# A change to a kernel

A Trainium2 kernel in Tile. Each change is traced through the code before it is run; then its result is given, and at the end why.

## The inputs

From the reference program:

~~~python
D_MODEL = 1024
BATCH = 1
SEQ = 1024
DEPTH = 1
DEC_BATCH = 1
DEC_SEQ = 512
PAST_LEN = 128
D_RNN = D_MODEL
RG_BLOCKS = 16
RG_BW = D_RNN // RG_BLOCKS
RG_C = 8.0
CONV_W = 4
CONV_LEFT = 2
HEAD_DIM = 64
HEADS_PER_GROUP = 8
ATT_GROUPS = ((128, 1), (512, 4), (2048, 16))
N_GROUPS = len(ATT_GROUPS)
ATT_W = N_GROUPS * HEADS_PER_GROUP * HEAD_DIM
ATT_OUT = HEADS_PER_GROUP * HEAD_DIM
ATT_BLOCK = 64
ROT_DIM = HEAD_DIM // 4
ROPE_THETA = 500000.0
D_FF = ((-(-8 * D_MODEL // 3) + 255) // 256) * 256
N_MOD = 6
EPS = 1e-6
NEG_INF = -1e30
IN_SPLITS = (D_RNN, 2 * D_RNN, 2 * D_RNN + ATT_W, 2 * D_RNN + 2 * ATT_W, 2 * D_RNN + 3 * ATT_W)
IN_COLS = 2 * D_RNN + 3 * ATT_W + 2 * D_MODEL
kernel_name = 'griffin_dilated_window_adaln_encoder'
_drawn_inputs = setup_inputs
def setup_inputs(seed: int = 0) -> dict:
    key = jax.random.key(seed)
    ks = jax.random.split(key, 24)
    def nrm(k, shape, s):
        return jax.random.normal(k, shape, jnp.float32) * s
    a0 = jax.random.uniform(ks[15], (DEPTH, 2, D_RNN), jnp.float32, minval=0.9, maxval=0.999)
    return {
        'x_prompt': nrm(ks[0], (BATCH, SEQ, D_MODEL), 1.0),
        'x_sample': nrm(ks[1], (DEC_BATCH, DEC_SEQ, D_MODEL), 1.0),
        'c_prompt': nrm(ks[2], (BATCH, D_MODEL), 1.0),
        'c_sample': nrm(ks[3], (DEC_BATCH, D_MODEL), 1.0),
        'w_ada': nrm(ks[4], (DEPTH, D_MODEL, N_MOD * D_MODEL), 0.5 * D_MODEL ** -0.5),
        'b_ada': nrm(ks[5], (DEPTH, N_MOD * D_MODEL), 0.01),
        'norm1_g': 1.0 + nrm(ks[6], (DEPTH, D_MODEL), 0.02),
        'w_in': nrm(ks[7], (DEPTH, D_MODEL, IN_COLS), D_MODEL ** -0.5),
        'conv_w': nrm(ks[8], (DEPTH, CONV_W, D_RNN), CONV_W ** -0.5),
        'conv_b': nrm(ks[9], (DEPTH, D_RNN), 0.01),
        'rg_wa': nrm(ks[10], (DEPTH, 2, RG_BLOCKS, RG_BW, RG_BW), RG_BW ** -0.5),
        'rg_ba': nrm(ks[11], (DEPTH, 2, RG_BLOCKS, RG_BW), 0.01),
        'rg_wx': nrm(ks[12], (DEPTH, 2, RG_BLOCKS, RG_BW, RG_BW), RG_BW ** -0.5),
        'rg_bx': nrm(ks[13], (DEPTH, 2, RG_BLOCKS, RG_BW), 0.01),
        'rg_lambda': jnp.log(a0) - jnp.log1p(-a0),
        'w_br_rnn': nrm(ks[16], (DEPTH, D_RNN, D_MODEL), D_RNN ** -0.5),
        'w_br_attn': nrm(ks[17], (DEPTH, ATT_OUT, D_MODEL), ATT_OUT ** -0.5),
        'w_out': nrm(ks[18], (DEPTH, D_MODEL, D_MODEL), D_MODEL ** -0.5),
        'norm2_g': 1.0 + nrm(ks[19], (DEPTH, D_MODEL), 0.02),
        'w_ffn_in': nrm(ks[20], (DEPTH, D_MODEL, 2 * D_FF), D_MODEL ** -0.5),
        'w_ffn_out': nrm(ks[21], (DEPTH, D_FF, D_MODEL), D_FF ** -0.5),
        'final_g': 1.0 + nrm(ks[22], (D_MODEL,), 0.02),
    }
def setup_inputs(seed=0):
    import zlib
    import numpy as np
    out = dict(_drawn_inputs(seed))
    spreads = {}
    factors = {'b_ada': 4.696,
     'norm1_g': 8.0,
     'conv_b': 8.0,
     'rg_ba': 41.61,
     'rg_bx': 37.085,
     'norm2_g': 8.0,
     'final_g': 8.057}
    for name, (base, spread) in spreads.items():
        noise = np.random.default_rng([zlib.crc32(name.encode()), seed]).standard_normal(out[name].shape)
        drawn = base * np.exp(spread * noise) if base else spread * noise
        out[name] = __import__('jax').numpy.asarray(drawn.astype(out[name].dtype))
    for name, factor in factors.items():
        out[name] = (out[name] * factor).astype(out[name].dtype)
    return out
~~~

## The kernel

This version passes the check below. Parts that the changes do not touch are left out, as marked.

~~~python
from collections import deque
from contextlib import ExitStack
import numpy as np
import concourse.bass as bass
import concourse.tile as tile
from concourse import mybir
from concourse._compat import with_exitstack
F32 = mybir.dt.float32
F32R = mybir.dt.float32r
BF16 = mybir.dt.bfloat16
AF = mybir.ActivationFunctionType
ALU = mybir.AluOpType
PSUM = bass.MemoryType.PSUM
P = 128
D = 1024
KD = 8
SEQS = ((0, 1024), (1024, 512))
T = 1536
NCH = 3
# ... lines 20 to 25 stand in the diff
FILL, NR, NA = (2, 5), 3, 3
SHUF = list(range(8, 16)) + list(range(8)) + list(range(16, 32))
def att_plan(g):
    d = DILS[g]
    blocks, tiles = [], []
    if g == 2:
        for i in range(NT):
            blocks.append((P * i, P))
            tiles.append((P * i, P, 256 if i < 8 else 384, [(i, 0, P)]))
        return blocks, tiles
    for base, n in SEQS:
        L = n // d
        for r in range(d):
            b = base + r * L
            if L == P:
                blocks.append((b, P))
                tiles.append((b, P, 64, [(len(blocks) - 1, 0, P)]))
                continue
            edges = [0] + list(range(64, L, P)) + [L]
            first = len(blocks)
            for a, e in zip(edges[:-1], edges[1:]):
                blocks.append((b + a, e - a))
            for i in range(L // P):
                lo, hi = max(0, P * i - 64), min(L, P * i + 192)
                use = []
                for m in (first + i, first + i + 1):
                    o, w = blocks[m]
                    use.append((m, o - b - lo, w))
                tiles.append((b + lo, hi - lo, 64 if i == 0 else 0, use))
    return blocks, tiles
@with_exitstack
def encoder_kernel(
    ctx: ExitStack, tc: tile.TileContext,
    x, cT, c, w_ada1, w_ada2, b_ada1, vecs, final_g, w_in, w_bra, w_brb, w_out, w_fi, w_fo, gw,
    rope, mask, ident, y_prompt, y_sample, dbg=None, manual=True,
):
    nc = tc.nc
    v, s, g_, pe, sp = nc.vector, nc.scalar, nc.gpsimd, nc.tensor, nc.sync
    def dram(name, shape):
        if dbg is not None and name in dbg:
            return dbg[name]
        return tc.dram_tile(shape, F32, name=name)
    od = [dram(f"od{g}", [T, 4, P]) for g in range(3)]
    statd = dram("statd", [3, T, 16])
    rnnd = dram("rnnd", [KD, P, T])
    gated = dram("gated", [16, P, T])
# ... lines 72 to 77 stand in the diff
    const = ctx.enter_context(tc.tile_pool(name="const", bufs=1))
    act1 = ctx.enter_context(tc.tile_pool(name="act1", bufs=6))
    wts = ctx.enter_context(tc.tile_pool(name="wts", bufs=2))
    tmp = ctx.enter_context(tc.tile_pool(name="tmp", bufs=2))
    psm = ctx.enter_context(tc.tile_pool(name="psm", bufs=4, space=PSUM))
    pss = ctx.enter_context(tc.tile_pool(name="pss", bufs=4, space=PSUM))
    def mmb():
        return psm.tile([P, CH], F32, tag="mm", name="mm")
    def sdb():
        return pss.tile([P, CH], F32, tag="sd", name="sd")
    idt = const.tile([P, P], F32, name="idt")
    vec = const.tile([P, 144], F32, name="vec")
    AB = const.tile([P, 4, 2, KD], F32, name="AB")
    mod = const.tile([P, 4, 2, KD], F32, name="mod")
    st = const.tile([P, 64], F32, name="st")
    side = deque()
    debt = [0.0]
    def drive(gen, rate=1.0):
        for _ in gen:
            debt[0] += rate
            while debt[0] >= 1.0:
                debt[0] -= 1.0
                if side:
                    side.popleft()()
    def drain():
        while side:
            side.popleft()()
    class Stream:
        def __init__(self, srcs, pool=wts, shape=(P, KD, P), raw="raw", hi="hi", lo="lo", rb=None):
            self.srcs, self.pool, self.shape = srcs, pool, list(shape)
            self.tags, self.rb = (raw, hi, lo), rb
            self.raws, self.parts = {}, {}
            self.nl = self.ns = 0
        def load(self, n):
            while self.nl < min(n, len(self.srcs)):
                t = self.pool.tile(self.shape, F32, tag=self.tags[0], bufs=self.rb, name="wraw")
                sp.dma_start(out=t, in_=self.srcs[self.nl])
                self.raws[self.nl] = t
                self.nl += 1
        def split(self, n, eng=v):
            self.load(n)
            while self.ns < min(n, len(self.srcs)):
                t = self.raws.pop(self.ns)
                hi = self.pool.tile(self.shape, F32R, tag=self.tags[1], name="whi")
                lo = self.pool.tile(self.shape, F32R, tag=self.tags[2], name="wlo")
                split(t, hi, lo, eng)
                self.parts[self.ns] = (hi, lo)
                self.ns += 1
        def get(self, i):
            self.load(i + 1)
            self.split(i + 1)
            return self.parts.pop(i)
        def ahead(self, i):
            self.load(i + 2)
            self.split(i + 2)
            self.load(i + 3)
    def split(t, hi, lo, eng=v):
        s.copy(out=hi, in_=t)
        eng.tensor_tensor(out=lo, in0=t, in1=hi.bitcast(F32), op=ALU.subtract)
    def mm3(ps, w, xs, nk, k0=0, first=True, last=True):
        hi, lo = w
        xh, xl = xs
        for k in range(k0, nk):
            a = first and k == 0
            z = last and k == nk - 1
            pe.matmul(ps, lhsT=hi(k), rhs=xh(k), start=a, stop=False)
            pe.matmul(ps, lhsT=hi(k), rhs=xl(k), start=False, stop=False)
            pe.matmul(ps, lhsT=lo(k), rhs=xh(k), start=False, stop=z)
    def rstd(dst, ss, n):
        a = st[:, 32:32 + n]
        b = st[:, 40:40 + n]
        v.tensor_scalar(out=a, in0=ss, scalar1=1.0 / D, scalar2=EPS, op0=ALU.mult, op1=ALU.add)
        s.sqrt(out=b, in_=a)
        v.reciprocal(out=dst, in_=b)
        v.tensor_tensor(out=b, in0=dst, in1=dst, op=ALU.mult)
        v.tensor_tensor(out=b, in0=b, in1=a, op=ALU.mult)
        v.tensor_scalar(out=b, in0=b, scalar1=-0.5, scalar2=1.5, op0=ALU.mult, op1=ALU.add)
        v.tensor_tensor(out=dst, in0=dst, in1=b, op=ALU.mult)
# ... lines 156 to 161 stand in the diff
        zorder += [j, 8 + j]
        if j in FILL:
            zorder.append(mgs.pop(0))
    zorder += mgs[:NR]
    for g in range(3):
        for j in range(4):
            zorder += [16 + 4 * g + j, 28 + 4 * g + j, 40 + 4 * g + j]
    zorder += mgs[NR:]
    zs = Stream([w_in[i].rearrange("p (k m) -> p k m", k=KD) for i in zorder])
    p0s = ctx.enter_context(ExitStack())
    p0 = p0s.enter_context(tc.tile_pool(reuse_waits="tile", name="p0", bufs=1))
    ct = p0.tile([P, KD, 2], F32, name="ct")
    cb = p0.tile([P, 2, D], F32, name="cb")
    sp.dma_start(out=ct, in_=cT)
    sp.dma_start(out=cb, in_=c.partition_broadcast(P))
    s.activation(out=ct, in_=ct, func=AF.Silu)
    s.activation(out=cb, in_=cb, func=AF.Silu)
    xt = []
    def loadx(t):
        a = p0.tile([P, D], F32, tag="x", bufs=8, name="xt")
        sp.dma_start(out=a, in_=x[t * P:(t + 1) * P, :])
        xt.append(a)
    def norm_sq(t):
        jk = tmp.tile([P, D], BF16, tag="t2", name="jk")
# ... lines 186 to 196 left out
    def ada_load(hf):
        b1[hf] = p0.tile([2, CH], F32, tag="b1", name="b1")
        sp.dma_start(out=b1[hf], in_=b_ada1[:, hf * CH:(hf + 1) * CH])
# ... lines 200 to 211 left out
        jk = tmp.tile([P, D], BF16, tag="t2", name="jk")
# ... lines 213 to 217 left out
    def ada_done(hf):
# ... lines 219 to 225 left out
        g1 = vec[:, kr].unsqueeze(1).to_broadcast([P, 2, 4])
        v.scalar_tensor_tensor(out=AB[:, 0, :, kr], in0=m1, scalar=1.0, in1=g1, op0=ALU.add, op1=ALU.mult)
    def h_tiles():
        h.append(tuple(act1.tile([P, KD, CH], F32R, tag="a", name=nm) for nm in ("hh", "hl")))
    def h_tr(cc, k):
        ps = sdb()
# ... lines 232 to 234 left out
    def h_ev(cc, k, ps):
        hh, hl = h[cc]
        q = 0 if cc < 2 else 1
        tt = p0.tile([P, CH], F32, tag="ht", bufs=3, name="ht")
# ... lines 239 to 272 left out
    def zgroup(w, cc, xs=None, nk=KD):
        hh, hl = xs if xs is not None else h[cc]
        hi, lo = w
        ps = mmb()
        W = (lambda k: hi[:, k], lambda k: lo[:, k])
        X = (lambda k: hh[:, k], lambda k: hl[:, k])
        half = nk // 2
        mm3(ps, W, X, half, last=False)
        yield None
        mm3(ps, W, X, nk, k0=half, first=False)
        yield ps
# ... lines 284 to 288 left out
        for cc in range(NCH):
# ... lines 290 to 346 left out
        def f(ps, cc):
            t = tmp.tile([P, CH], F32, tag="t2", name="gs")
            s.activation(out=t, in_=ps, func=AF.Sigmoid)
            g_.dma_start(out=gated[i, :, cc * CH:(cc + 1) * CH], in_=t)
# ... lines 351 to 358 left out
    with ExitStack() as sc:
        pr = sc.enter_context(tc.tile_pool(reuse_waits="tile", name="pr", bufs=1))
# ... lines 361 to 382 left out
        def big(nm, dt=F32):
            return pr.tile([P, T], dt, tag="r", bufs=11, name=nm)
        def xr_evac(xp):
            def f(ps, cc):
                o = 2 + cc * CH if cc < 2 else 1028
                s.copy(out=xp[:, o:o + CH], in_=ps)
            return f
        def gr_evac(gg):
            def f(ps, cc):
                s.copy(out=gg[:, cc * CH:(cc + 1) * CH], in_=ps)
            return f
        gparts = []
        zero = tmp.tile([P, 4, P], F32, tag="t2", name="zero")
        v.memset(zero, 0.0)
        for i in range(1):
            gparts.append([pr.tile([P, 4, P], F32R, name=f"g{nm}{i}") for nm in ("hi", "lo")])
# ... lines 399 to 438 left out
                def f():
                    r, i = R[f"r{dd}"], R[f"i{dd}"]
                    a0 = R[f"a{dd}"] = big("a0")
                    s.activation(out=a0, in_=r, func=AF.Exp, scale=kk[:, 1, dd, j:j + 1])
                    s.activation(out=r, in_=r, func=AF.Tanh, scale=kk[:, 2, dd, j:j + 1])
                    g_.tensor_tensor(out=i, in0=i, in1=R["xc"], op=ALU.mult)
                    v.scalar_tensor_tensor(out=r, in0=a0, scalar=1.0, in1=r, op0=ALU.add, op1=ALU.mult)
                    v.tensor_scalar(out=a0, in0=r, scalar1=-1.0, scalar2=1.0, op0=ALU.mult, op1=ALU.add)
                    v.scalar_tensor_tensor(out=r, in0=a0, scalar=1.0, in1=r, op0=ALU.add, op1=ALU.mult)
# ... lines 448 to 452 left out
                def f():
                    r, i, a0 = R[f"r{dd}"], R[f"i{dd}"], R[f"a{dd}"]
                    v.tensor_tensor(out=i, in0=i, in1=r, op=ALU.mult)
                    for b0, n in SEQS:
                        a_, u_, o_ = a0[:, b0:b0 + n], i[:, b0:b0 + n], r[:, b0:b0 + n]
                        if dd:
                            a_, u_, o_ = a_[:, ::-1], u_[:, ::-1], o_[:, ::-1]
                        v.tensor_tensor_scan(out=o_, data0=a_, data1=u_, initial=0.0, op0=ALU.mult, op1=ALU.add)
# ... lines 461 to 498 left out
        for _ in range(NR):
            drive(mg_tile())
        drain()
    with ExitStack() as sc:
        pa = sc.enter_context(tc.tile_pool(reuse_waits="tile", name="pa", bufs=2))
        rp = pa.tile([P, 2, T], F32, name="rp", bufs=1)
        mk = pa.tile([P, 512], F32, name="mk", bufs=1)
        sp.dma_start(out=rp, in_=rope)
        sp.dma_start(out=mk, in_=mask)
# ... lines 508 to 514 left out
        def rope_evac(dst, d, scale):
            def f(ps, cc):
                t1 = pa.tile([P, CH], F32, tag="t1", name="t1")
                sh = pa.tile([P, CH], F32, tag="sh", name="sh")
                cols = slice(cc * CH, (cc + 1) * CH)
                v.scalar_tensor_tensor(out=t1, in0=ps, scalar=scale, in1=rp[:, 0, cols], op0=ALU.mult, op1=ALU.mult)
                v.stream_shuffle(sh, ps, SHUF)
                v.scalar_tensor_tensor(out=sh, in0=sh, scalar=scale, in1=rp[:, 1, cols], op0=ALU.mult, op1=ALU.mult)
                v.tensor_tensor(out=fold(dst, cc, d), in0=unf(t1, d), in1=unf(sh, d), op=ALU.add)
            return f
        def v_evac(dst, d):
            def f(ps, cc):
                s.copy(out=fold(dst, cc, d), in_=unf(ps, d))
            return f
        def att_side(g, j, qf, kf, vf, sg):
# ... lines 530 to 536 left out
                def f():
                    ps = sdb()
                    n0 = order[lo]
                    w = blocks[n0][1]
                    for n in range(lo, hi):
                        o, w = blocks[order[n]]
                        pe.transpose(ps[:w, (n - lo) * P:(n - lo + 1) * P], vf[:, o:o + w], idt)
                    s.copy(out=vt[:w, lo:hi, :], in_=ps[:w, :(hi - lo) * P].rearrange("p (n m) -> p n m", m=P))
# ... lines 545 to 550 left out
            def stA(i):
                def f():
                    ks, n, mc, use = tiles[i]
                    tt = i % 4
# ... lines 555 to 563 left out
                    for e in range(2):
                        v.tensor_tensor_reduce(out=sm[:, e, :n], in0=ps[e][:, :n], in1=mk[:, mc:mc + n],
                                               scale=1.0, scalar=BIG, op0=ALU.add, op1=ALU.min,
                                               accum_out=sg[:, i, 4 * j + e:4 * j + e + 1])
                    for e in range(2):
                        s.activation(out=sm[:, e, :n], in_=sm[:, e, :n], func=AF.Exp, scale=-1.0,
                                     bias=sg[:, i, 4 * j + e:4 * j + e + 1], accum_out=sg[:, i, 4 * j + 2 + e:4 * j + 3 + e])
# ... lines 571 to 588 left out
            def stC(i):
                def f():
                    use = tiles[i][3]
                    pt, ot = S.pop(i)
                    tt = i % 4
# ... lines 594 to 620 left out
        for g in range(3):
            sg = pa.tile([P, NT, 16], F32, tag="sg", bufs=2, name="sg")
# ... lines 623 to 630 left out
        for _ in range(NA):
            drive(mg_tile())
        drain()
    a2 = ctx.enter_context(ExitStack())
    act2 = a2.enter_context(tc.tile_pool(reuse_waits="tile", name="act2", bufs=4))
    def big2(nm, shape, dt=F32R):
        return act2.tile(shape, dt, tag="b", name=nm)
    att = []
    rnn = []
    def ada_slots(sl, first, last):
        def start():
            sp.dma_start(out=sl[:, 0:2, :], in_=c.partition_broadcast(P))
            s.activation(out=sl[:, 0:2, :], in_=sl[:, 0:2, :], func=AF.Silu)
            load(8 * first)
            load(8 * first + 1)
        def load(n):
            sp.dma_start(out=sl[:, 2 + n % 2, :], in_=w_ada2[8 + n])
        def ttr(n, q):
            def f():
                jk = tmp.tile([P, D], BF16, tag="t2", name="jk")
                v.tensor_tensor_reduce(out=jk, in0=sl[:, 2 + n % 2, :], in1=sl[:, q, :], scale=1.0, scalar=0.0,
                                       op0=ALU.mult, op1=ALU.add, accum_out=mod[:, n // 8, q, n % 8:n % 8 + 1])
                if q and n + 2 < 8 * last:
                    load(n + 2)
            return f
        def bias():
            bb = vec[:, 112:144].rearrange("p (a k) -> p a k", k=KD)
            for q in range(2):
                v.tensor_tensor(out=mod[:, first:last, q], in0=mod[:, first:last, q], in1=bb[:, first:last], op=ALU.add)
        return [start] + [ttr(n, q) for n in range(8 * first, 8 * last) for q in range(2)] + [bias]
    def gate_rows(i, m):
        ps = sdb()
        pe.transpose(ps[:16, :P], mod[:, m].rearrange("p a k -> p (a k)"), idt)
        gt = tmp.tile([16, P], F32, tag="t2", name="gt")
        s.copy(out=gt, in_=ps[:16, :P])
        g_.dma_start(out=gtd[i].rearrange("q (k p) -> (q k) p", p=P), in_=gt)
    def ada_second():
        def done():
# ... lines 669 to 675 stand in the diff
            S = {}
            ring = big2("ring", [P, 4096], F32)
            def tok(a, g, t):
                d = DILS[g]
                src, tt = (a[0:1024], t) if t < 8 else (a[1024:T], t - 8)
                n = P // d
                return src.rearrange("(r l) m -> l r m", r=d)[tt * n:(tt + 1) * n]
            def load(t):
                o3 = ring[:, (t % 2) * 1536:(t % 2 + 1) * 1536].rearrange("p (g m) -> p g m", g=3)
                for g in range(3):
                    sp.dma_start(out=o3[:, g], in_=tok(od[g].rearrange("t j m -> t (j m)"), g, t))
                S[t] = o3
            s3 = pc.tile([P, 3, NT, 16], F32, name="s3", bufs=1)
            w3 = pc.tile([P, 3, NT, 8], F32, name="w3", bufs=1)
            u3 = pc.tile([P, NT, 8], F32, name="u3", bufs=1)
            u4 = pc.tile([P, NT, 8], F32, name="u4", bufs=1)
            def weights():
                for g in range(3):
                    for t in range(NT):
                        sp.dma_start(out=s3[:, g, t, :], in_=tok(statd[g], g, t))
# ... lines 696 to 723 left out
            def tr(t):
# ... lines 725 to 731 left out
                cols = slice((t % 4) * P, (t % 4 + 1) * P)
                ps3 = ps.rearrange("p (j m) -> p j m", j=4)
                hi = att[cc][:, 0, :, cols]
# ... lines 735 to 741 left out
            for i in range(NT + 2):
                def f(i=i):
                    if i >= 2:
                        tr(i - 2)
                    if i < NT:
                        work(i)
                        if i + 2 < NT:
                            load(i + 2)
                side.append(f)
        comb()
        while mgi[0] < 14:
            drive(mg_tile(), 0.8)
        drain()
    with ExitStack() as sc:
        def rnn_load(cc):
            rh = act1.tile([P, KD, CH], F32R, tag="a", name="rh")
            rl = act1.tile([P, KD, CH], F32R, tag="a", name="rl")
            rnn.append((rh, rl))
            def f(k):
                a = wts.tile([P, 2, CH], F32, tag="raw", name="rraw")
                sp.dma_start(out=a, in_=rnnd[k:k + 2, :, cc * CH:(cc + 1) * CH].rearrange("k p n -> p k n"))
                split(a, rh[:, k:k + 2], rl[:, k:k + 2])
            for k in range(0, KD, 2):
# ... lines 765 to 771 stand in the diff
        glist = [(j + e, cc) for j in range(0, KD, 2) for cc in range(NCH) for e in range(2)]
        def gload(n):
            if n < KD * NCH:
                j, cc = glist[n]
                r = []
                for e in range(2):
                    t = pb.tile([P, CH], F32, tag=f"g{e}", bufs=2, name="gt")
                    g_.dma_start(out=t, in_=gated[8 * e + j, :, cc * CH:(cc + 1) * CH])
                    r.append(t)
                gq.append(r)
        i0 = zi[0]
        wl = [zs.get(i0), zs.get(i0 + 1)]
        def last2():
            for cc in range(NCH):
                for n in range(2):
                    for ps in zgroup(wl[n], cc):
                        if ps is not None:
                            mg_evac(14 + n)(ps, cc)
                        yield
                    if cc == 2:
                        was.split(n + 1)
                        wbs.split(n + 1)
# ... lines 794 to 809 left out
                    t = tmp.tile([P, CH], F32, tag="t2", name="mo")
# ... lines 811 to 815 left out
            a = wts.tile([P, D], F32, tag="raw", name="woraw")
            sp.dma_start(out=a, in_=w_out[k])
            raws.append(a)
        def wo_load():
            def f(k):
                if k % 4 == 0:
                    wo.append(tuple(act1.tile([P, 4, D], F32R, tag="a", name=nm) for nm in ("woh", "wol")))
                hi, lo = wo[k // 4]
                split(raws.popleft(), hi[:, k % 4], lo[:, k % 4])
                if k == 1:
                    ms.split(1)
                if k + 2 < KD:
                    wload(k + 2)
            for k in range(KD):
                side.append(lambda k=k: f(k))
        def merge():
            ww = {}
            for n, (j, cc) in enumerate(glist):
                if cc == 0:
                    ww[j] = was.get(j), wbs.get(j)
                if n == len(glist) - 3:
                    while side:
                        side.popleft()()
                if cc == 2 and j % 2 == 0:
                    was.load(j + 4)
                    wbs.load(j + 3)
                yield from mgroup(*ww[j], j, cc)
                gload(n + 2)
                if cc == 2:
                    was.split(j + 3)
                    was.load(j + 4)
                    wbs.split(j + 3)
                    wbs.load(j + 4)
                if n == len(glist) - 5:
                    wload(0)
                    wload(1)
# ... lines 852 to 967 stand in the diff
        sp.dma_start(out=fgb, in_=final_g.partition_broadcast(P))
        gt2 = {}
        n = 0
        for cc in range(NCH):
            q = 0 if cc < 2 else 1
            if q not in gt2:
                gt2[q] = po.tile([P, D], F32, tag="gt", name="gt2")
                sp.dma_start(out=gt2[q], in_=gtd[1, q:q + 1, :].partition_broadcast(P).rearrange("p a d -> p (a d)"))
            pp = [[(mmb if t < 2 else sdb)() for e in range(2)] for t in range(4)]
            xin = [po.tile([P, D], F32, tag="xin", bufs=8, name="xo") for t in range(4)]
            xs = [po.tile([P, D], F32, tag="xs", bufs=8, name="xs") for t in range(4)]
            for t in range(4):
                g_.dma_start(out=xin[t], in_=x1d[(4 * cc + t) * P:(4 * cc + t + 1) * P, :])
            last = cc == NCH - 1
            NK = NFF // 2 - (2 if last else 0)
            def prod(t, kp, parts, es=(0, 1)):
                fh, fl, wh, wl_ = parts
                cols = slice(t * P, (t + 1) * P)
                for k2 in range(2):
                    k = 2 * kp + k2
                    for (lt, w) in ((fh, wh), (fh, wl_), (fl, wh)):
# ... lines 989 to 1001 left out
            def scale(t, pp=pp, xs=xs, q=q):
                for e in range(2):
                    cols = slice(e * CH, (e + 1) * CH)
                    v.tensor_tensor(out=xs[t][:, cols], in0=pp[t][e], in1=gt2[q][:, cols], op=ALU.mult)
            def dest(t):
                return y_prompt[0, t * P:(t + 1) * P, :] if t < 8 else y_sample[0, (t - 8) * P:(t - 7) * P, :]
            def post(t, cc=cc, xin=xin, xs=xs):
                a = xin[t]
                for e in range(2):
                    cols = slice(e * CH, (e + 1) * CH)
                    v.tensor_tensor(out=a[:, cols], in0=a[:, cols], in1=xs[t][:, cols], op=ALU.add)
                    s.activation(out=xs[t][:, cols], in_=a[:, cols], func=AF.Square,
                                 accum_out=st[:, 8 * e + t:8 * e + t + 1])
                v.tensor_tensor(out=st[:, 16 + t:17 + t], in0=st[:, t:t + 1], in1=st[:, 8 + t:9 + t], op=ALU.add)
                rstd(st[:, 20 + t:21 + t], st[:, 16 + t:17 + t], 1)
                for e in range(2):
                    cols = slice(e * CH, (e + 1) * CH)
# ... lines 1019 to 1021 left out
            def post_half(t, e):
                a, b = xin[t], xs[t]
                cols = slice(e * CH, (e + 1) * CH)
                v.tensor_tensor(out=b[:, cols], in0=pp[t][e], in1=gt2[q][:, cols], op=ALU.mult)
                v.tensor_tensor(out=a[:, cols], in0=a[:, cols], in1=b[:, cols], op=ALU.add)
                s.activation(out=pp[t][e], in_=a[:, cols], func=AF.Square,
                             accum_out=st[:, 8 * e + t:8 * e + t + 1])
                (v if e and t == 3 else g_).tensor_tensor(out=b[:, cols], in0=a[:, cols], in1=fgb[:, cols], op=ALU.mult)
            def post_last(t0, n):
# ... lines 1031 to 1033 left out
                for t in range(t0 + n - 1, t0 - 1, -1):
# ... lines 1035 to 1037 left out
                    for e in range(2):
                        cols = slice(e * CH, (e + 1) * CH)
# ... lines 1040 to 1059 left out
def cols(a):
# ... lines 1061 to 1110 left out
def kernel(**inputs):
# ... lines 1112 to 1116 left out
    for name in _INS:
        a = np.ascontiguousarray(host[name])
        arrays[f"in_{name}_dram"] = a
        args.append(nc.dram_tensor(f"in_{name}_dram", a.shape, mybir.dt.from_np(a.dtype), kind="ExternalInput").ap())
    for i, (shape, dtype) in enumerate(_OUTS):
        dt = mybir.dt.from_np(np.dtype(dtype))
        args.append(nc.dram_tensor(f"out_{i}_dram", shape, dt, kind="ExternalOutput").ap())
# ... lines 1124 to 1127 left out
~~~

## The check

Each version is built for the chip and then run in the instruction-level simulator with its race detector on. The run must end, and the outputs must be finite and agree with the reference within bounds. A version can fail by a data race, a semaphore race, a deadlock, NaN or inf, wrong values, a read of memory that it has not written, or a refusal by the build. The simulator fills memory that was never written with NaN and refuses most reads of bytes that still belong to an earlier tile. Tile gives a tile its slot at its first write; tiles of one tag take their slots in the order in which the code first writes them, while other ready work may be reordered; a deadlock over slots is found when the kernel is built.

## Change 1, to the kernel above

~~~diff
--- before.py
+++ after.py
@@ -20,6 +20,7 @@
 CH = 512
 NT = 12
 NFF = 22
+HT = 384
 EPS = 1e-6
 DILS = (1, 4, 16)
 BIG = 1e30
@@ -72,6 +73,7 @@
     mergd = dram("mergd", [KD, P, T])
     x1d = dram("x1d", [T, D])
     ffd = dram("ffd", [NFF, P, T])
+    h2d = dram("h2d", [2, KD, P, HT])
     gtd = dram("gtd", [2, 2, D])
     if manual:
         ctx.enter_context(tc.manual_schedule())
@@ -156,6 +158,7 @@
     sp.dma_start(out=vec, in_=vecs)
     sp.dma_start(out=idt, in_=ident)
     h = []
+    WORDER = (0, 3, 1, 4, 2, 5, 6, 7, 8, 9, 10, 11)
     mgs = list(range(52, 68))
     zorder = [mgs.pop(0), mgs.pop(0)]
     for j in range(KD):
@@ -669,7 +672,7 @@
             g2 = vec[:, 8:16].unsqueeze(1).to_broadcast([P, 2, KD])
             v.scalar_tensor_tensor(out=AB[:, 2], in0=mod[:, 2], scalar=1.0, in1=g2, op0=ALU.add, op1=ALU.mult)
             v.tensor_copy(out=AB[:, 3], in_=mod[:, 1])
-        return ada_slots(big2("ada", [P, 4, D], F32), 0, 3) + [done, lambda: gate_rows(0, 0)]
+        return ada_slots(big2("ada", [P, 4, D], F32), 0, 4) + [done, lambda: gate_rows(0, 0), lambda: gate_rows(1, 3)]
     with ExitStack() as sc:
         pc = sc.enter_context(tc.tile_pool(reuse_waits="tile", name="pc", bufs=2))
         def comb():
@@ -765,7 +768,7 @@
                 side.append(lambda k=k: f(k))
         wo = []
         was = Stream([w_bra[j].rearrange("p (k m) -> p k m", k=KD) for j in range(KD)])
-        ms = Stream([mergd[:, :, t * P:(t + 1) * P].rearrange("k p n -> p k n") for t in range(NT)])
+        ms = Stream([mergd[:, :, t * P:(t + 1) * P].rearrange("k p n -> p k n") for t in WORDER])
         pb = sc.enter_context(tc.tile_pool(reuse_waits="tile", name="pb", bufs=2))
         wbs = Stream([w_brb[j].rearrange("p (k m) -> p k m", k=4) for j in range(KD)], pool=pb, shape=(P, 4, P), rb=1)
         gq = deque()
@@ -852,116 +855,265 @@
                 if n == len(glist) - 3:
                     wo_load()
         side.extend(ada_second())
-        drive(merge(), 0.7)
-    h2 = []
-    with ExitStack() as sc:
-        pw = sc.enter_context(tc.tile_pool(reuse_waits="tile", name="pw", bufs=1))
-        def h2tiles(cc):
-            pool, tag = (act1, "a") if cc == 0 else (act2, "b")
-            h2.append(tuple(pool.tile([P, KD, CH], F32R, tag=tag, name=nm) for nm in ("h2h", "h2l")))
-        gt1 = {}
-        def wo_tile(t):
-            q = 0 if t < 8 else 1
-            if q not in gt1:
-                gt1[q] = pw.tile([P, D], F32, tag="gt", name="gt1")
-                sp.dma_start(out=gt1[q], in_=gtd[0, q:q + 1, :].partition_broadcast(P).rearrange("p a d -> p (a d)"))
-            xin = pw.tile([P, D], F32, tag="xin", bufs=2, name="xin")
-            sp.dma_start(out=xin, in_=x[t * P:(t + 1) * P, :])
-            mh, ml = ms.get(t)
-            pp = [mmb(), mmb()]
-            for k in range(KD):
-                wh, wl_ = wo[k // 4]
-                kk_ = k % 4
-                for (lt, w) in ((mh, wh), (mh, wl_), (ml, wh)):
-                    for e in range(2):
-                        pe.matmul(pp[e], lhsT=lt[:, k], rhs=w[:, kk_, e * CH:(e + 1) * CH],
-                                  start=(k == 0 and lt is mh and w is wh), stop=(k == KD - 1 and lt is ml))
-                if k == 1:
-                    ms.ahead(t)
-                if k == KD - 1:
-                    yield
-            for e in range(2):
-                cols = slice(e * CH, (e + 1) * CH)
-                v.tensor_tensor(out=pp[e], in0=pp[e], in1=gt1[q][:, cols], op=ALU.mult)
-                v.tensor_tensor(out=xin[:, cols], in0=pp[e], in1=xin[:, cols], op=ALU.add)
-                s.activation(out=pp[e], in_=xin[:, cols], func=AF.Square, accum_out=st[:, 2 * t + e:2 * t + e + 1])
-            g_.dma_start(out=x1d[t * P:(t + 1) * P, :], in_=xin)
-            v.tensor_tensor(out=st[:, 2 * t:2 * t + 1], in0=st[:, 2 * t:2 * t + 1], in1=st[:, 2 * t + 1:2 * t + 2],
-                            op=ALU.add)
-            xs = pw.tile([P, D], F32, tag="xs", name="xs")
-            rstd(st[:, 48:49], st[:, 2 * t:2 * t + 1], 1)
-            v.tensor_scalar(out=xs, in0=xin, scalar1=st[:, 48:49], scalar2=None, op0=ALU.mult)
+        drive(merge(), 0.85)
+    a2.close()
+    slot = [wo[0][0], wo[0][1], wo[1][0], wo[1][1]]
+    slot += [act1.tile([P, 4, D], F32R, tag="a", name="slot") for _ in range(2)]
+    slot = [a.rearrange("p a b -> p (a b)") for a in slot]
+    tops = ctx.enter_context(ExitStack())
+    tp = tops.enter_context(tc.tile_pool(name="tp", bufs=1, reuse_waits="tile"))
+    U = 4 * HT
+    top = tp.tile([P, 10 * U], F32R, name="top")
+    flat = tp.tile([P, 5632], F32, name="flat")
+    def f32(a):
+        return a.bitcast(F32)
+    PROD = (
+        (1, ("u1", "g0", ALU.add), ("11", "22", ALU.add)),
+        (2, ("u0", "u1", ALU.add), ("11", None, None)),
+        (5, ("g0", "g1", ALU.add), ("22", None, None)),
+        (6, ("u0", "g0", ALU.subtract), ("11", "12", ALU.add)),
+        (7, ("g1", "u1", ALU.subtract), ("21", "22", ALU.add)),
+        (4, ("u1", None, None), ("21", "11", ALU.subtract)),
+        (3, ("g0", None, None), ("12", "22", ALU.subtract)),
+    )
+    cslot = [top[:, 2 * U * i:2 * U * (i + 1)] for i in range(5)]
+    cslot += [slot[4][:, :2 * U], slot[5][:, :2 * U], slot[3][:, :2 * U]]
+    def cparts(i):
+        a = cslot[i].rearrange("p (a k n) -> p a k n", a=2, k=4)
+        return a[:, 0], a[:, 1]
+    place = [list(range(7)), [7] + list(range(6))]
+    pend = []
+    def combo(c, quads, cols):
+        _, _, (a, b, op) = PROD[c]
+        hi, lo = (x[:, :, cols] for x in cparts(place[0][c]))
+        if b is None:
+            s.copy(out=hi, in_=quads[a])
+            v.tensor_tensor(out=lo, in0=quads[a], in1=f32(hi), op=ALU.subtract)
+            return
+        t = tmp.tile([P, 4, P], F32, tag="t2", name="sum")
+        g_.tensor_tensor(out=t, in0=quads[a], in1=quads[b], op=op)
+        s.copy(out=hi, in_=t)
+        v.tensor_tensor(out=lo, in0=t, in1=f32(hi), op=ALU.subtract)
+    raw = [flat[:, 1024 * i:1024 * (i + 1)].rearrange("p (k n) -> p k n", k=KD) for i in range(2)]
+    xins = [flat[:, 2048 + 1024 * i:2048 + 1024 * (i + 1)] for i in range(2)]
+    gtt = flat[:, 4096:5120]
+    gts = []
+    def wo_tile(n, t):
+        q = 0 if t < 8 else 1
+        if q not in gts:
+            gts.append(q)
+            sp.dma_start(out=gtt, in_=gtd[0, q:q + 1, :].partition_broadcast(P).rearrange("p a d -> p (a d)"))
+        xin = xins[n % 2]
+        sp.dma_start(out=xin, in_=x[t * P:(t + 1) * P, :])
+        mh, ml = ms.get(n)
+        pp = [mmb(), mmb()]
+        for k in range(KD):
+            wh, wl_ = wo[k // 4]
+            kk_ = k % 4
+            for (lt, w) in ((mh, wh), (mh, wl_), (ml, wh)):
+                for e in range(2):
+                    pe.matmul(pp[e], lhsT=lt[:, k], rhs=w[:, kk_, e * CH:(e + 1) * CH],
+                              start=(k == 0 and lt is mh and w is wh), stop=(k == KD - 1 and lt is ml))
+            if k == 1:
+                ms.ahead(n)
+            if k % 2:
+                yield k
+        for e in range(2):
+            cols = slice(e * CH, (e + 1) * CH)
+            v.tensor_tensor(out=pp[e], in0=pp[e], in1=gtt[:, cols], op=ALU.mult)
+            v.tensor_tensor(out=xin[:, cols], in0=pp[e], in1=xin[:, cols], op=ALU.add)
+            s.activation(out=pp[e], in_=xin[:, cols], func=AF.Square, accum_out=st[:, 2 * t + e:2 * t + e + 1])
+        g_.dma_start(out=x1d[t * P:(t + 1) * P, :], in_=xin)
+        v.tensor_tensor(out=st[:, 2 * t:2 * t + 1], in0=st[:, 2 * t:2 * t + 1], in1=st[:, 2 * t + 1:2 * t + 2],
+                        op=ALU.add)
+        rstd(st[:, 48 + n % 2:49 + n % 2], st[:, 2 * t:2 * t + 1], 1)
+        def scale():
+            v.tensor_scalar(out=xin, in0=xin, scalar1=st[:, 48 + n % 2:49 + n % 2], scalar2=None, op0=ALU.mult)
+        def half(b):
             def f():
-                cc = t // 4
-                if t % 4 == 0:
-                    h2tiles(cc)
-                cols = slice((t % 4) * P, (t % 4 + 1) * P)
-                for b in range(2):
-                    ps = sdb()
-                    tt = tmp.tile([P, 4, P], F32, tag="t2", name="tt")
-                    for n in range(4):
-                        k = 4 * b + n
-                        pe.transpose(ps[:, n * P:(n + 1) * P], xs[:, k * P:(k + 1) * P], idt)
-                    for n in range(4):
-                        k = 4 * b + n
-                        s.activation(out=tt[:, n], in_=ps[:, n * P:(n + 1) * P], func=AF.Identity,
-                                     scale=AB[:, 2, q, k:k + 1], bias=AB[:, 3, q, k:k + 1])
-                    hi = h2[cc][0][:, 4 * b:4 * b + 4, cols]
-                    v.tensor_copy(out=hi, in_=tt)
-                    v.tensor_tensor(out=h2[cc][1][:, 4 * b:4 * b + 4, cols], in0=tt, in1=hi.bitcast(F32),
-                                    op=ALU.subtract)
-            side.append(f)
-            yield
-        while side:
-            side.popleft()()
-        for t in range(NT):
-            for n, _ in enumerate(wo_tile(t)):
-                if n == 0 and side:
-                    side.popleft()()
+                ps = sdb()
+                for m in range(4):
+                    pe.transpose(ps[:, m * P:(m + 1) * P], xin[:, (4 * b + m) * P:(4 * b + m + 1) * P], idt)
+                for m in range(4):
+                    k = 4 * b + m
+                    s.activation(out=raw[n % 2][:, k], in_=ps[:, m * P:(m + 1) * P], func=AF.Identity,
+                                 scale=AB[:, 2, q, k:k + 1], bias=AB[:, 3, q, k:k + 1])
+            return f
+        def store():
+            hf, o = divmod(t - 6, 3)
+            g_.dma_start(out=h2d[hf, :, :, o * P:(o + 1) * P].rearrange("k p n -> p k n"), in_=raw[n % 2])
+        pend[:] = [scale, half(0), half(1)]
+        if t >= 6:
+            pend.append(store)
+        elif n % 2:
+            quads = {"11": raw[0][:, :4], "21": raw[0][:, 4:], "12": raw[1][:, :4], "22": raw[1][:, 4:]}
+            i = n // 2
+            pend.append(lambda: side.extend(
+                [lambda c=c: combo(c, quads, slice(i * P, (i + 1) * P)) for c in (1, 0, 2, 3, 4, 5, 6)]))
+    NP = 7 * 2 * NFF
     ffs = Stream([ffd[2 * n:2 * n + 2, :, cc * CH:(cc + 1) * CH].rearrange("k p n -> p k n")
                   for cc in range(NCH) for n in range(NFF // 2)], shape=(P, 2, CH))
-    fos = Stream([w_fo[2 * n:2 * n + 2].rearrange("k p n -> p k n")
-                  for cc in range(NCH) for n in range(NFF // 2)], pool=act1, shape=(P, 2, D), raw="a", hi="a", lo="a")
-    fis = Stream([w_fi[i].rearrange("p (k m) -> p k m", k=KD) for i in range(2 * NFF)])
+    class Slots:
+        def __init__(self):
+            self.nl = self.ns = 0
+            self.n = NCH * NFF // 2
+            self.raw = None
+        def at(self, i):
+            a = slot[(3, 1, 2)[i % 3]].rearrange("p (a k n) -> p a k n", a=2, k=2)
+            return a[:, 0], a[:, 1]
+        def load(self, n):
+            if self.raw is None:
+                self.raw = act1.tile([P, 2, 2, D], F32, tag="a", name="foraw")
+            while self.nl < min(n, self.n):
+                kp = 2 * (self.nl % (NFF // 2))
+                sp.dma_start(out=self.raw[:, self.nl % 2], in_=w_fo[kp:kp + 2].rearrange("k p n -> p k n"))
+                self.nl += 1
+        def split(self, n):
+            while self.ns < min(n, self.n):
+                hi, lo = self.at(self.ns)
+                for k in range(2):
+                    split(self.raw[:, self.ns % 2, k], hi[:, k], lo[:, k])
+                self.ns += 1
+        def get(self, i):
+            self.load(i + 1)
+            self.split(i + 1)
+            return self.at(i)
+        def ahead(self, i):
+            self.load(i + 2)
+            self.split(i + 2)
+            self.load(i + 3)
+    fos = Slots()
+    wraws = {}
+    ring = [slot[i][:, 1024 * e:1024 * (e + 1)] for i in range(3) for e in range(4)]
+    def wraw(p):
+        if p < 2 * NFF:
+            for nm, e in (("g", 0), ("u", 1)):
+                a = wts.tile([P, D], F32, tag=("raw", "hi", "lo")[p % 3], name="wf")
+                sp.dma_start(out=a, in_=w_fi[2 * (p % NFF) + e])
+                wraws[p, nm + "0"] = a[:, :CH]
+                wraws[p, nm + "1"] = a[:, CH:]
+    nsum, nbuilt, sums = [0], [0], {}
+    def presum(upto):
+        while nsum[0] < min(upto, NP):
+            m = nsum[0]
+            nsum[0] += 1
+            p, c = divmod(m, 7)
+            _, (a, b, op), _ = PROD[c]
+            sums[m] = wraws[p, a]
+            if b is not None:
+                sums[m] = tmp.tile([P, CH], F32, tag="t2", name="sum")
+                g_.tensor_tensor(out=sums[m], in0=wraws[p, a], in1=wraws[p, b], op=op)
+    def build(upto):
+        presum(upto)
+        while nbuilt[0] < min(upto, NP):
+            m = nbuilt[0]
+            nbuilt[0] += 1
+            r = ring[(m + 4) % 12]
+            t = sums.pop(m)
+            s.copy(out=r[:, :CH], in_=t)
+            v.tensor_tensor(out=r[:, CH:], in0=t, in1=f32(r[:, :CH]), op=ALU.subtract)
+    drain()
+    for n, t in enumerate(WORDER):
+        todo = list(pend)
+        for k in wo_tile(n, t):
+            if k == 1:
+                for _ in range(4):
+                    if side:
+                        side.popleft()()
+            else:
+                drain()
+                for f in todo[(k - 3) // 2:(k - 1) // 2 if k < 7 else None]:
+                    f()
+            if n == NT - 1 and k == 1:
+                wraw(0)
+                wraw(1)
+            if n == NT - 1 and k == 3:
+                build(8)
     with ExitStack() as sc:
-        pf = sc.enter_context(tc.tile_pool(reuse_waits="tile", name="pf", bufs=1))
-        sg = {}
-        def fg_evac(ps, cc):
-            sg[cc] = pf.tile([P, CH], F32, tag="sg", bufs=4, name="sg")
-            s.activation(out=sg[cc], in_=ps, func=AF.Silu)
-        def fu_evac(i, ps, cc):
-            t = pf.tile([P, CH], F32, tag="ff", bufs=3, name="ff")
-            v.tensor_tensor(out=t, in0=ps, in1=sg.pop(cc), op=ALU.mult)
-            g_.dma_start(out=ffd[i, :, cc * CH:(cc + 1) * CH], in_=t)
-        def grp(w, cc, e, i):
-            for ps in zgroup(w, cc, h2[cc]):
-                if ps is not None:
-                    fg_evac(ps, cc) if e == 0 else fu_evac(i, ps, cc)
-                yield
-        def ffn_in():
-            w2 = [fis.get(0), fis.get(1)]
-            for cc in range(NCH):
-                for e in range(2):
-                    yield from grp(w2[e], cc, e, 0)
-            for i in range(2, 2 * NFF):
-                w = fis.get(i)
-                for cc in range(NCH):
-                    yield from grp(w, cc, i % 2, i // 2)
-                    if cc == 0:
-                        fis.ahead(i)
-                if i == 2:
-                    while side:
-                        side.popleft()()
-                    side.extend(ada_slots(act1.tile([P, 4, D], F32, tag="a", name="ada"), 3, 4))
-                    side.append(lambda: gate_rows(1, 3))
-                if i == 2 * NFF - 3:
+        TX = [flat[:, o:o + HT] for a in (0, 2048, 4096, 4096 + 2 * HT) for o in (a, a + HT)]
+        mix = [flat[:, o:o + 2 * HT].rearrange("p (k n) -> p k n", k=2) for o in (1024, 3072)]
+        sec = [slot[i][:, 2 * U:2 * U + 2 * HT] for i in (3, 4, 5)]
+        sec = [f32(a).rearrange("p (k n) -> p k n", k=2) for a in sec]
+        halves = [(c, b) for c in range(7) if PROD[c][2][1] is not None for b in range(2)]
+        H2 = [[h2d[j, 4 * i:4 * i + 4].rearrange("k p n -> p k n") for j in range(2)] for i in range(2)]
+        def quad(nm):
+            return H2[int(nm[0]) - 1][int(nm[1]) - 1]
+        def sload(i):
+            if i < len(halves):
+                c, b = halves[i]
+                sp.dma_start(out=sec[i % 3], in_=quad(PROD[c][2][1])[:, 2 * b:2 * b + 2])
+        def pass1(c):
+            _, _, (a, b, op) = PROD[c]
+            hi, lo = cparts(place[1][c])
+            sp.dma_start(out=f32(lo), in_=quad(a))
+            for e in range(2):
+                r = slice(2 * e, 2 * e + 2)
+                t = f32(lo[:, r])
+                if b is not None:
+                    i = halves.index((c, e))
+                    t = mix[e]
+                    (v if e else g_).tensor_tensor(out=t, in0=f32(lo[:, r]), in1=sec[i % 3], op=op)
+                    sload(i + 3)
+                s.copy(out=hi[:, r], in_=t)
+                v.tensor_tensor(out=lo[:, r], in0=t, in1=f32(hi[:, r]), op=ALU.subtract)
+        def product(m, ps):
+            p, c = divmod(m, 7)
+            bh, bl = cparts(place[p // NFF][c])
+            r = ring[(m + 4) % 12]
+            more = c > 3
+            for k in range(4):
+                kc = slice(k * P, (k + 1) * P)
+                hi, lo = r[:, kc], r[:, CH + k * P:CH + (k + 1) * P]
+                pe.matmul(ps, lhsT=hi, rhs=bh[:, k], start=k == 0 and not more, stop=False, skip_group_check=more)
+                pe.matmul(ps, lhsT=hi, rhs=bl[:, k], start=False, stop=False, skip_group_check=more)
+                pe.matmul(ps, lhsT=lo, rhs=bh[:, k], start=False, stop=k == 3, skip_group_check=more)
+        todo = list(pend)
+        for p in range(2 * NFF):
+            P1, P2, P3, P4 = (a[:, :HT] for a in (mmb(), mmb(), sdb(), sdb()))
+            X, Y, u2, r = TX[p % 2], TX[2 + p % 2], TX[4 + p % 2], TX[6 + p % 2]
+            i, t0 = p % NFF, (p // NFF) * 2 * HT
+            for c, ps in enumerate((P1, P2, P3, P4, P1, P2, P3)):
+                m = 7 * p + c
+                product(m, ps)
+                if c == 0:
+                    wraw(p + 2)
+                    s.copy(out=Y, in_=P1)
+                elif c == 1:
+                    s.copy(out=r, in_=P2)
+                elif c == 2:
+                    v.tensor_tensor(out=r, in0=P3, in1=r, op=ALU.add)
+                    v.tensor_tensor(out=Y, in0=Y, in1=r, op=ALU.subtract)
+                elif c == 3:
+                    v.tensor_tensor(out=Y, in0=P4, in1=Y, op=ALU.add)
+                elif c == 4:
+                    v.tensor_tensor(out=X, in0=P1, in1=r, op=ALU.subtract)
+                elif c == 5:
+                    v.tensor_tensor(out=X, in0=P2, in1=X, op=ALU.add)
+                    s.activation(out=X, in_=X, func=AF.Silu)
+                elif c == 6:
+                    s.activation(out=u2, in_=P3, func=AF.Silu)
+                    v.tensor_tensor(out=X, in0=X, in1=P2, op=ALU.mult)
+                    sp.dma_start(out=ffd[i, :, t0:t0 + HT], in_=X)
+                    v.tensor_tensor(out=Y, in0=P3, in1=Y, op=ALU.add)
+                    v.tensor_tensor(out=Y, in0=Y, in1=u2, op=ALU.mult)
+                    sp.dma_start(out=ffd[i, :, t0 + HT:t0 + 2 * HT], in_=Y)
+                build(m + 9)
+                if todo:
+                    todo.pop(0)()
+                if p == 2 and c < 3:
+                    sload(c)
+                if p == 3 and c == 0:
+                    pass1(0)
+                if p == NFF - 1 and c < 6:
+                    pass1(c + 1)
+                if p == 2 * NFF - 1 and c == 0:
+                    fos.load(1)
+                if p == 2 * NFF - 1 and c == 3:
                     fos.load(2)
-                    fos.split(1)
-                if i == 2 * NFF - 2:
                     ffs.load(2)
-            ffs.split(1)
-        drive(ffn_in(), 0.7)
-    a2.close()
+        fos.split(1)
+        ffs.split(1)
+    tops.close()
     with ExitStack() as sc:
         po = sc.enter_context(tc.tile_pool(reuse_waits="tile", name="po", bufs=1))
         fgb = po.tile([P, D], F32, name="fgb")
~~~

### Trace

1. The hunks in order.
- Constants: `HT = 384`.
- DRAM: new `h2d`, [2, 8, 128, 384].
- `WORDER`: a permutation of the 12 token tiles.
- `ada_second`: slots 0..4 instead of 0..3, plus `gate_rows(1, 3)`; touches `mod[:, 3]`, `gtd[1]`.
- `ms`: sources follow `WORDER`.
- Main hunk: `drive` rate 0.85; `a2.close()` moves up; six `slot` views in tag "a"; `top` (15360 F32R) and `flat` (5632 F32) in pool `tp`; `wo_tile` rewritten; FFN-in becomes a seven-product scheme on `P1..P4`; `fos` becomes `Slots`; `wraw` uses tags "raw", "hi", "lo".

2. `ada_slots(…, 0, 4)`: n runs 0..31 and loads `w_ada2[8..39]`, the rows that the two old calls covered together. `bb` has four rows (`vec[:, 112:144]`). Indices fit.

3. Space. `tp` takes 61440 + 22528 = 83968 bytes; `act2` (4 × 16384) and `pw`/`pf` are gone by then. Some lines are left out, so the total is not formed here.

4. Algebra. With weights [[g0, g1], [u0, u1]] and h blocks B(k-half, token-half), c = 0..6 give M1, M2, M5, M6, M7, M4, M3.
- P1 = M1, then + M7; P2 = M2, then + M4; P3 = M5, then + M3; P4 = M6.
- `r` = M2 + M5. `X` = M1 + M7 − M2 − M5 + M2 + M4 = C11.
- P2 = C21, P3 = C12. `Y` = M1 − M2 − M5 + M6 + M5 + M3 = C22.
- So `X` = silu(C11)·C21 and `Y` = silu(C12)·C22, the gate-times-up products.
`a[:, :CH]` is k = 0..3 of the `p (k m)` layout. `WORDER` pairs tiles 0/3, 1/4, 2/5, that is columns i·128 of tokens 0..383 and 384..767; `store` uses `divmod(t - 6, 3)` for the second pass. The values are right on paper.

5. PSUM. Each P owns a bank. For c > 3 the matmuls have `start=False` and add where the c − 4 product left the written-bits set; the Trainium skill, "PSUM — Partial Sum Buffer", allows a synchronised read of a partial sum, and Tile orders the `s.copy` reads. No other `start=True` hits that bank in between.

6. Ring. `build(8)` at n = 11, k = 3 writes `ring[4..11]`, which is `slot[1]`, `slot[2]` = `wo[0][1]`, `wo[1][0]`. Is `wo[1][0]` still needed? At the yield k = 3, matmuls k = 4..7 are not yet written, and they read `wo[k // 4]` = `wo[1]`: `wh = wo[1][0]`, `wl_ = wo[1][1]`. The list is `[wo[0][0], wo[0][1], wo[1][0], wo[1][1]]`, so `slot[2]` is `wo[1][0]`.
- m = 0..3: (m+4) % 12 = 4..7, `slot[1]` = `wo[0][1]`, last read at k = 3. Free.
- m = 4..7: 8..11, `slot[2]` = `wo[1][0]`, columns 0..4095, all four `kk_`.
These writes precede, in code order, the matmuls `rhs=w[:, kk_, …]` with `w is wh` for k = 4..7 of tile 11. Tile orders those reads after the writes, so they read FFN weight sums in place of `w_out` hi. The second half of the contraction for tokens 1408..1535 is wrong on every schedule. The bytes are finite and belong to the same tile, so neither NaN nor an unwritten read follows.

7. Can `build(8)` itself be built? `presum(8)` allocates tag "t2" tiles (`tmp`, `bufs=2`) for m = 0, 1, 2, 3, 4 and 7, all by `g_.tensor_tensor`, before any consumer is written. m = 0 and 1 take the two slots. m = 2 needs the release of `sums[0]`, read by `s.copy` and `v.tensor_tensor` of `build` m = 0, later in code but on other engines. Those write `ring[4]`, waiting only on PE matmuls k ≤ 3, already written. Consumer m needs only `sums[m]` and consumer m − 1 ahead in its queue; `sums[m]` needs consumer m − 2. The chain resolves; no cycle among these. Under `tc.manual_schedule()` each engine keeps its own order, and that order is consistent here. How the manual schedule treats a tile whose slot is freed by a later-written instruction is not stated; the Trainium skill does not say.

8. `wraw` slots (`wts`, 2 per tag). At n = 11, k = 1: `ms.get(11)` holds one "hi" and one "lo"; `ms.ahead(11)` loads nothing, so "raw" is free and `wraw(0)` takes both. `wraw(1)` needs two "hi": the g tile takes the slot of tile 10; the u tile needs the slot of `mh` for tile 11, released after matmul k = 7.

9. Does that close a cycle? `presum(8)` includes m = 7: p = 1, c = 0, `("u1", "g0", add)`, which reads `wraws[1, "u1"]`, the tile waiting on `mh`. `build` m = 7 writes `ring[11]` = `slot[2][:, 3072:4096]` = `wo[1][0][:, 3, :]`. Matmul k = 7 reads `wh[:, 3, …]` and is written after that write, so it waits on it. The chain:
- matmul k = 7 waits on `s.copy(out=r[:, :CH], in_=t)` of m = 7;
- that waits on `sums[7]`;
- that waits on the DMA into the u tile of `wraw(1)`;
- that waits for a "hi" slot, held by the g tile (readers: `sums[7]` and later) and by `mh` (reader: matmul k = 7).
Neither slot can be released. This is a cycle over slots, independent of scheduling. It corrects step 6 in rank: the build stops before any wrong value is computed.

10. Remaining places.
- `todo` slices: k = 3 gives [0:1], k = 5 gives [1:2], k = 7 gives [2:], so `scale`, `half(0)`, then the rest; all run before `xins[n % 2]` is reloaded two tiles on.
- `combo` for pair n = 0, 1 is queued at n = 2, k = 7 and drained by n = 3, k = 3; `half(0)` of tile n = 2 rewrites `raw[0]` at n = 3, k = 5, after it.
- `TX[0]` at p = 0 overlaps `raw[0]`, while tile 11 uses `raw[1]` and `xins[1]` (3072..4095); `Y` = `TX[2]` lies at 2048. `mix` is first used at p = 3. Disjoint in time.
- `cslot[7]` and `sec[0]` share `slot[3]` at 0..3071 and 3072..3839. `pass1(c + 1)` overwrites `cslot[c]` after product c of p = 21.
- `Slots.raw` needs a seventh "a" tile at p = 43 while six `slot` tiles are referenced; `slot[0]` is read by ring products through m = 307 ((307+4) % 12 = 11; m = 299 uses index 3), so it frees after m = 299 and the load at m = 301 proceeds.
- DMAs into `f32(lo)` and `sec` use F32 views; whether the builder accepts them ahead of an F32R matmul is not settled by the printed lines.

11. Weighing. The slot cycle of step 9 is certain and is found at build; the overwrite of `wo[1][0]` in step 6 would give wrong values only if the build went through. A builder refusal for space or F32R views is possible but unsupported. The order of tiles in `wo` is printed and fixes `slot[2]`. The forecast is a deadlock.

Verdict before the run: it deadlocks (chance of passing: 6 in 100).

### Result

The version deadlocked.

~~~text
DeadlockException: Deadlock detected!
Tile wf_13607 (needed by I-13608, InstDMACopy from kernel.py::992) is waiting for a slot of tag 'hi' of pool 'wts' (bufs=2); all of that tag's slots are held by wf_13605, whi_13511.
If the tiles on a line above must be live at the same time, raise bufs= for their tag or give some of them another tag.
  line 1276, in kernel: with tile.TileContext(nc) as tc:
~~~

## Trying a fix

Step 9 found it: `wf_13607` is the `u` tile of `wraw(1)`, `wf_13605` its `g` tile, `whi_13511` the `mh` of tile 11. Step 6 gives the root: `slot[2]` is `wo[1][0]`. Reordering `slot` puts both halves of `wo[0]` under `ring[4..11]`.

~~~diff
--- before.py
+++ after.py
@@ -858,5 +858,5 @@
         drive(merge(), 0.85)
     a2.close()
-    slot = [wo[0][0], wo[0][1], wo[1][0], wo[1][1]]
+    slot = [wo[1][0], wo[0][0], wo[0][1], wo[1][1]]
     slot += [act1.tile([P, 4, D], F32R, tag="a", name="slot") for _ in range(2)]
     slot = [a.rearrange("p a b -> p (a b)") for a in slot]
~~~

`build(8)` now overwrites only `wo[0]`, last read at k = 3, so matmul k = 7 no longer waits for it and `mh` can release its slot. `wo[1][0]` becomes `slot[0]`, first rewritten by `build(9)` after tile 11, and `wo[1][1]` stays `slot[3]`. No space is added, and `slot[0]` still frees after m = 299. Left-out lines and hidden faults in the later pass remain the risk, a modest one. Chance of passing: 87 in 100.

The patched version passed the check.

The run confirms that reordering `slot` removes the cycle; the patched version was not run on a chip. The patch cures the fault and also spares `wo[1][0]` from the overwrite. No part of the change is lost, but the build of m = 7 still needs the u tile, whose slot `mh` frees after matmul k = 7, so that build comes after the last matmul of tile 11 that reads `mh`. Moving `wraw(1)` behind the loop, with `build(7)` inside it and `slot` left in its old order, would also break the cycle, but by the code m = 4, 5 and 6 would still overwrite parts of `wo[1][0]` that tile 11 has yet to read; that form was not run.

## Why change 1 failed

By the code and the message, a third tile of a tag with `bufs=2` needs a release that does not depend on its own first write. A write through a view of a tile still in use also precedes every read of the same bytes that is written later. Before the change, the FFN weights were fetched and split after the `wo_tile` loop, and into tiles of their own, so neither rule was touched.

On a chip. The build stops while the instructions are being ordered, so no program exists and nothing reaches a chip.

The trace in hindsight. Steps 6, 8 and 9 decided it. The patched version keeps the third "hi" tile and passes, so the view onto `wo[1][0]` closed the cycle, not the count alone.

Step 10 is false in "`slot[0]` is read by ring products through m = 307": m = 305, 306 and 307 give ring indices 9, 10 and 11, which are `slot[2]`. The last read is at m = 299, so the step's "frees after m = 299" is true. It also says that six `slot` tiles are referenced at p = 43, but `slot[5]` holds `cslot[6]` and `sec[2]`, neither touched after p = 21.

Step 7's "`sums[m]` needs consumer m − 2" does not hold for m = 7: m = 5 and 6 allocate no tile, so `sums[7]` waits on consumer 3 for its slot, and also on the u tile of `wraw(1)`.

The doubts on space (step 3), F32R views (step 10) and slot release under the manual schedule (step 7) are settled for the build and simulator by the patched version. Step 6's wrong values were never run.

To carry over. When a prefetch or weight build is moved ahead of the last uses of the tiles that it reuses, count the live tiles of each borrowed tag against `bufs`, and map each reused view to the tile beneath it. Then check whether the instruction that frees a slot waits, directly or through others, on work that needs that slot, for instance by reading bytes that the moved work writes.
